# A change to a kernel

A Trainium2 kernel in raw Bass. Each change is traced through the code before it is run; then its result is given, and at the end why.

## The inputs

From the reference program:

~~~python
D_MODEL = 1024
BATCH = 1
SEQ = 256
DEPTH = 2
GRID_W = 64
SSM_WIDTH = D_MODEL
SSM_GROUP = 16
SSM_GROUPS = SSM_WIDTH // SSM_GROUP
SSM_STATE = 64
SSM_DIRS = 2
LOG_STEP_MIN = math.log(1e-3)
LOG_STEP_MAX = math.log(1e-1)
N_HEADS = 16
N_KV_HEADS = 4
HEAD_DIM = D_MODEL // N_HEADS
Q_PER_KV = N_HEADS // N_KV_HEADS
ROPE_AXIS_DIM = HEAD_DIM // 2
ROPE_THETA = 10000.0
ATTN_BLOCK = 128
QKV_WIDTH = (N_HEADS + 2 * N_KV_HEADS) * HEAD_DIM
D_FF = ((8 * D_MODEL // 3 + 127) // 128) * 128
N_EXPERTS = 8
TOP_K = 2
D_FF_EXPERT = 7 * D_MODEL // 2
N_EVEN = (DEPTH + 1) // 2
N_ODD = DEPTH // 2
NORM_EPS = 1e-6
kernel_name = "hybrid_s5_axial_gqa_moe_encoder"
~~~

The reference program's inputs, by name, type and shape:

~~~text
x: float32 [1, 256, 1024]
norm_gains: float32 [2, 4, 1024]
ssm_w_in: float32 [1, 1024, 1024]
ssm_lambda_re: float32 [1, 2, 64, 64]
ssm_lambda_im: float32 [1, 2, 64, 64]
ssm_log_step: float32 [1, 2, 64]
ssm_b_re: float32 [1, 2, 64, 64, 16]
ssm_b_im: float32 [1, 2, 64, 64, 16]
ssm_c_re: float32 [1, 2, 64, 16, 64]
ssm_c_im: float32 [1, 2, 64, 16, 64]
ssm_d: float32 [1, 1024]
ssm_w_glu: float32 [1, 1024, 1024]
ssm_w_out: float32 [1, 1024, 1024]
ffn_w_gate: float32 [1, 1024, 2816]
ffn_w_up: float32 [1, 1024, 2816]
ffn_w_down: float32 [1, 2816, 1024]
attn_w_qkv: float32 [1, 1024, 1536]
attn_q_gain: float32 [1, 64]
attn_k_gain: float32 [1, 64]
attn_w_out: float32 [1, 1024, 1024]
moe_w_router: float32 [1, 1024, 8]
moe_w_gate: float32 [1, 8, 1024, 3584]
moe_w_up: float32 [1, 8, 1024, 3584]
moe_w_down: float32 [1, 8, 3584, 1024]
~~~

## The kernel

This version passes the check below. Parts that the changes do not touch are left out, as marked.

~~~python
import concourse.bass as bass
from concourse import mybir
from contextlib import ExitStack
WIDE = (144, 256)
def hybrid_trunk(nc, x_in, norm_gains, ssm_w_in, ssm_lambda_re, ssm_lambda_im, ssm_log_step,
                 ssm_b_re, ssm_b_im, ssm_c_re, ssm_c_im, ssm_d, ssm_w_glu, ssm_w_out,
                 ffn_w_gate, ffn_w_up, ffn_w_down, attn_w_qkv, attn_q_gain, attn_k_gain,
                 attn_w_out, moe_w_router, moe_w_gate, moe_w_up, moe_w_down,
                 rope_cos, rope_sin, out, stop=99):
    f32, i32 = mybir.dt.float32, mybir.dt.int32
    ALU, ACT, AX = mybir.AluOpType, mybir.ActivationFunctionType, mybir.AxisListType
    MUL, ADD, SUB = ALU.mult, ALU.add, ALU.subtract
    P = 128
    SEQ, D = x_in.shape[1], x_in.shape[2]
    NT, KD = SEQ // P, D // P
    DIRS, GROUPS, ST = ssm_lambda_re.shape[1:]
    GC = D // GROUPS
    CH = P // GC
    NC = SEQ // CH
    GP = GROUPS // 2
    DG = DIRS * GP
    NPOW = CH + 1
    SB = 4
    NB = DG // SB
    EPS = 1e-6
    IW = 256
    ITEM = KD * IW
    SLOTS = 21
    FF_STEPS = ffn_w_gate.shape[2] // IW
    EXP, EFF = moe_w_gate.shape[1], moe_w_gate.shape[3]
    EX_STEPS = EFF // IW
    HALF = EX_STEPS // 2
    QKV = attn_w_qkv.shape[2]
    NH, HD = D // attn_q_gain.shape[1], attn_q_gain.shape[1]
    NKV = (QKV // HD - NH) // 2
    HPK = NH // NKV
    QK = NH + NKV
    assert HALF * 3 == SLOTS and EX_STEPS == 2 * HALF and CH * GC == P and NC * CH == SEQ
    ctx = ExitStack()
    with ctx:
        def sb(name, shape, dt=f32):
            return ctx.enter_context(nc.sbuf_tensor(name, shape, dt))
        sems = {}
        def sg(name):
            if name not in sems:
                sems[name] = ctx.enter_context(nc.semaphore(name))
            return sems[name]
        BIGW = 53056
        FIXED = 448
        fixed = sb("fixed", [P, FIXED])
        cnt_i = sb("cnt_i", [1, EXP], i32)
        BIGW_ = BIGW - FIXED
        with nc.sbuf_tensor("big", [P, BIGW_], f32) as big:
            pass
        with ExitStack() as reuse:
            slot_f = [reuse.enter_context(nc.sbuf_tensor(f"slot{i}", [P, ITEM], f32)) for i in range(SLOTS)]
            ff_f = reuse.enter_context(nc.sbuf_tensor("ff_f", [P, 2048], f32))
# ... lines 58 to 64 left out
        ps = ctx.enter_context(nc.psum_tensor("ps", [P, 8, 512], f32))
        x_scr = nc.dram_tensor("x_scr", (P, NT * D), f32, kind="Internal").ap()
        k_scr = nc.dram_tensor("k_scr", (GROUPS, GC, 15 * GC), f32, kind="Internal").ap()
        def shaped(v, *shape):
            names = "abcd"[:len(shape)]
            return v.rearrange(f"p ({' '.join(names)}) -> p {' '.join(names)}",
                               **{names[i]: shape[i] for i in range(len(shape) - 1)})
        def at(off, *shape):
            n = 1
            for s in shape:
                n *= s
            assert off + n <= BIGW
            v = fixed[:, off - BIGW_:off - BIGW_ + n] if off >= BIGW_ else big[:, off:off + n]
            return v if len(shape) == 1 else shaped(v, *shape)
        TOP = BIGW - 448
# ... lines 80 to 88 left out
        def slot(n):
            return at((n % SLOTS) * ITEM, KD, IW)
        def slot_down(n):
            return at((n % SLOTS) * ITEM, 2, D)
        RA, RDS, RC, REZ, RB = 0, 8192, 20480, 28672, 36864
# ... lines 94 to 99 left out
        w_in = at(RA, 4, KD, IW)
        xbd = at(RA, 2, DG, 2, NC)
        u_grp = at(RB, GROUPS, CH, GC)
        u_tok = at(RA, CH, D)
        w_glu = at(RB, 4, KD, IW)
        w_out0 = at(REZ, 4, KD, IW)
        bbar = at(RDS, 2, DG + 1, GC)
        cP = at(RDS + 2080, 2, DG, GC)
        S_ = at(RDS + 4128, 2, DG, NC)
        bP = at(RDS + 4128, 2, DG, GC)
        pw = at(RDS + 8224, 2, NPOW, DG)
        pd = at(RDS + 9376, 2, NPOW, DG)
        def tmp(n):
            assert n < 27
            return at(RDS + 10528 + 64 * n, DG)
        yg = at(RDS + 4128, GROUPS, NC)
        gT = at(RDS + 4128 + 2048, KD, SEQ)
        mT = hT
        wt = [at(RC + 1024 * i, 2, SB, P) for i in range(2)]
        wm = [at(RC + 2048 + 1024 * i, SB, 2, P) for i in range(2)]
        kall = at(RC, 2, 8, 15, GC)
        kzero = at(RC + 3840, 2, 8, GC)
        mtmp = [at(RC + 5800 + 576 * i, SB * NPOW * GC) for i in range(4)]
        ptmp = [mtmp[2:4], [at(RC + 4100 + 576 * i, SB * NPOW * GC) for i in range(2)]]
        toe = [at(REZ, GROUPS // 2, P), at(RC + 4096, GROUPS // 2, P)]
        g_tok = at(RA, CH, D)
        ec = at(REZ, 2, DG, NC)
        zz = at(REZ + 4096, 2, DG, NC)
        vv = [at(i, 2, SB, NPOW, GC) for i in (N1 + 1024, RB + 3 * ITEM)]
        raw_b = at(RB, 2, P, GC)
        raw_c = at(RB + 4096, 2, GC, P)
        raw_l = at(REZ, 4, P)
        raw_g = at(REZ + 512, P)
        raw_s = at(REZ + 640, 2)
        raw_d = at(REZ + 704, GC)
        raw_dx = at(REZ + 768, CH, GC)
        uc = at(HT, GROUPS, NC)
        ud = at(N1, GROUPS, NC)
        tmp8 = at(N1, GP, NC)
        r8t = at(N1 + 1024 + 1152, GP, NC)
        sig = at(N1, KD, SEQ)
        dcol = at(52352, GROUPS)
        sil = [ff_f[:, 256 * i:256 * i + 256] for i in range(2)]
        hid_lo = [ff_r[:, 1024 + 256 * i:1280 + 256 * i] for i in range(2)]
        hid_f = ff_f[:, 1536:1792]
        hid_hi_r = [ff_r[:, 512 + 256 * i:768 + 256 * i] for i in range(2)]
# ... lines 146 to 159 left out
        UNITS = NT * NH // 2
# ... lines 161 to 191 left out
        SEL_AT = 3
        CHUNKS = EFF // P
        EI = 3 * EX_STEPS
        block = ctx.enter_context(nc.Block())
        w_in_v = [w[0].rearrange("(k p) n -> p k n", p=P) for w in (ssm_w_in, ssm_w_glu, ssm_w_out)]
        def cols(w, j):
            return w.rearrange("(k p) n -> p k n", p=P)[:, :, j * IW:(j + 1) * IW]
        def rows(w, j):
            return w[j * IW:(j + 1) * IW, :].rearrange("(f p) n -> p f n", p=P)
# ... lines 201 to 203 left out
        ITEM_QKV = len(items)
        items += [cols(attn_w_qkv[0], j) for j in range(QKV // IW)]
        ITEM_WO = len(items)
        items += [cols(attn_w_out[0], j) for j in range(D // IW)]
        ITEM_MOE = len(items)
        full = [f"item_in_slot{n}" for n in range(SLOTS)]
        FF_SLOTS = 10
        QKV_HI = (17, 18, 19, 20, 0, 1)
        def raw_slot(n):
            return n % FF_SLOTS if n < ITEM_QKV else (n - ITEM_QKV + 3 if n < ITEM_WO else n - ITEM_WO + 13)
        def hi_slot(n):
            return FF_SLOTS + n % FF_SLOTS if n < ITEM_QKV else (QKV_HI[n - ITEM_QKV] if n < ITEM_WO else n - ITEM_WO + 9)
        def before_hi(n):
            if n < ITEM_QKV:
                return n - FF_SLOTS if n >= FF_SLOTS else None
            return (27, 28, 29, None, 30, 31, 29, 30, 31, 32)[n - ITEM_QKV]
        def down_view(n):
            return n < ITEM_QKV and n % 3 == 2
        def hi_lo(n):
            shape = (2, D) if down_view(n) else (KD, IW)
            return shaped(slot_r[hi_slot(n)][:, :], *shape), shaped(slot_r[raw_slot(n)][:, :], *shape)
        def raw(n):
            return shaped(slot_f[raw_slot(n)][:, :], *((2, D) if down_view(n) else (KD, IW)))
        HT_LO = (None,) + tuple(shaped(v[:, :], KD, SEQ) for v in (nat_r, slot_r[2], slot_r[17]))
        def item_full(n):
            return sg(full[raw_slot(n)]), 16 * sum(raw_slot(k) == raw_slot(n) for k in range(n + 1))
        TR_BANKS = ((0, 1, 2, 3), (4, 5, 6, 7), (0, 1, 6, 7), (0, 1, 2, 3))
        Q_BANKS, K_BANKS = (0, 1, 2, 6), (7, 3)
        def item_read(n):
            if n == ITEM_QKV - 1:
                return sg("mix_done"), 2 * NT
            if n >= ITEM_WO:
                return sg("mix_done"), 3 * NT
            if n < ITEM_QKV:
                return sg("gu_done" if n % 3 < 2 else "down_done"), 2 * (n // 3) + 2
            return sg("proj_done"), NT
        def moe_item_full(e, m):
            earlier = sum(raw_slot(k) == m % SLOTS for k in range(ITEM_MOE))
            return sg(full[m % SLOTS]), 16 * (earlier + m // SLOTS + 1) + 32 * e
        @block.sync
        def _(sp):
# ... lines 245 to 261 left out
            for t in range(NT):
                sp.wait_ge(sg("u_act"), t + 1)
                for s in range(CH):
                    sp.dma_start(u_tok[16 * t:16 * t + 16, s, :], nat[s:P:CH, t, :]).then_inc(sg("u_tok_in"), 16)
            sp.wait_ge(sg("uc_tr"), 4)
            for i in range(3):
                sp.dma_start(w_glu[:, i, :, :], w_in_v[1][:, :, i * IW:(i + 1) * IW]).then_inc(sg(f"mix_w{i}"), 16)
            k_w = k_scr.rearrange("(q j a) s x -> j a s q x", j=SB, a=2)
            for hf in range(2):
# ... lines 271 to 278 left out
                else:
                    sp.wait_ge(sg("y_state"), NB)
                for s in range(CH):
                    sp.dma_start(toe[hf][GC * s:GC * (s + 1), :, :],
# ... lines 283 to 308 left out
            def moe_item(e, m):
                j, kind = divmod(m, 3)
                js = slice(j * IW, (j + 1) * IW)
                if kind < 2:
                    w = (moe_w_gate, moe_w_up)[kind][0, bass.ds(e, 1), :, js].rearrange("e (k p) n -> p (e k) n", p=P)
                    dst = slot(m)
                else:
                    w = moe_w_down[0, bass.ds(e, 1), js, :].rearrange("e (f p) n -> p (e f) n", p=P)
                    dst = slot_down(m)
                sp.dma_start(dst, w).then_inc(sg(full[m % SLOTS]), 16)
            def moe_wait_read(e, m):
                prev = m - SLOTS + (EI if m < SLOTS else 0)
                expert = e - 1 if m < SLOTS else e
                sp.wait_ge(sg("moe_gu" if prev % 3 < 2 else "moe_down"), CHUNKS * expert + 2 * (prev // 3) + 2)
            sp.wait_ge(sg("x_done"), 4)
            sp.dma_start(x_scr[:, :], x.rearrange("p t d -> p (t d)")).then_inc(sg("x_stored"), 16)
            LATE = range(9, 18)
# ... lines 326 to 360 left out
        def _(pool):
            step = [0]
            def link(ins):
                step[0] += 1
                ins.then_inc(sg("pool_step"), 1)
                pool.wait_ge(sg("pool_step"), step[0])
# ... lines 367 to 371 left out
            def rstd_of(n):
                for t in range(NT):
                    pool.wait_ge(sg("ms_ready"), NT * n + t + 1)
                    pool.tensor_tensor(rstd[:, t:t + 1], msq[:, t:t + 1], nhalf[:, 0:1], ALU.pow).then_inc(sg("rstd_ready"), 1)
            def rstd_pair(n):
                for t in range(NT):
                    for i in range(2):
                        pool.wait_ge(sg("ms_ready"), NT * n + 2 * t + i + 1)
                        pool.tensor_tensor(rstd[:, t:t + 1], msq[:, t:t + 1], nhalf[:, 0:1], ALU.pow).then_inc(sg("rstd_ready"), 1)
            rstd_of(0)
            pool.wait_ge(sg("bbar_ready"), 1)
            for b in range(NB):
# ... lines 384 to 388 left out
                for i, (bi, ti) in enumerate(((0, 1), (1, 0))):
                    pool.tensor_tensor(ptmp[b % 2][i][:, 0:SB * P].rearrange("p (g s i) -> p g s i", g=SB, s=CH),
                                       bbar[:, bi, s, :].unsqueeze(2).to_broadcast([P, SB, CH, GC]),
                                       pt[:, ti].rearrange("p s g -> p g s").unsqueeze(3).to_broadcast([P, SB, CH, GC]),
                                       MUL).then_inc(sg("wt_pool"), 1)
                if b >= NB - 8:
                    if b == NB - 8:
                        pool.wait_ge(sg("uc_tr"), 4)
                    z = b - (NB - 8)
                    pool.memset(xbd.rearrange("p r g a c -> p (r g a c)")[:, z * 1024:(z + 1) * 1024], 0.0).then_inc(sg("xbd_zero"), 1)
            for b in range(NB):
                d, q = divmod(b, NB // 2)
                s = slice(SB * b, SB * (b + 1))
                pt = pw[:, :, :, s] if d == 0 else pd[:, :, :, s]
                pool.wait_ge(sg("wt_ready"), NB - 1 + b) if b < 2 else pool.wait_ge(sg("v_ready"), b - 1)
                for i, (ci, ti) in enumerate(((0, 1), (1, 0))):
                    pool.tensor_tensor(ptmp[b % 2][i].rearrange("p (g s i) -> p g s i", g=SB, s=NPOW),
# ... lines 406 to 439 left out
        def _(act):
            step = [0]
            def link(ins):
                step[0] += 1
                ins.then_inc(sg("act_step"), 1)
                act.wait_ge(sg("act_step"), step[0])
            def nat_sq(t, src):
                return nat[:, t, :] if len(src.shape) == 2 else nat[:, t, :].rearrange("p (a b) -> p a b", a=2)
            def sum_squares(t, src):
                act.activation(nat_sq(t, src), src, ACT.Square, accum_out=ssq[:, t:t + 1]).then_inc(sg("ssq_ready"), 1)
            def norm_sums(n, bank):
                for t in range(NT):
                    act.wait_ge(sg("mix_done"), NT * n + t + 1)
                    sum_squares(t, ps[:, bank + 2 * t:bank + 2 * t + 2, :])
                    act.wait_ge(sg("x_done"), NT * n + t + 1)
                    sum_squares(t, x[:, t, :])
            def split(n):
                act.wait_ge(*item_full(n))
                if before_hi(n) is not None:
                    act.wait_ge(*item_read(before_hi(n)))
                act.activation(hi_lo(n)[0], raw(n), ACT.Copy).then_inc(sg("w_hi"), 1)
            def hT_hi(n, banks, gain):
                for b in (0, 2):
                    act.wait_ge(sg("tr_ready" if n < 3 else "oT_tr"), (4 * n if n < 3 else 0) + b + 1)
                    for k in (2 * b, 2 * b + 1):
                        ins = act.activation(hT_r[:, k, :], ps[:, banks[b], (k % 2) * SEQ:(k % 2 + 1) * SEQ], ACT.Copy,
                                             scale=1.0 if gain is None else gcol[:, gain * 8 + k:gain * 8 + k + 1])
                    ins.then_inc(sg("hT_hi"), 1)
            def hT_half(n, gain):
                for b in (0, 2):
                    act.wait_ge(sg("tr_ready"), 4 * n + b + 1)
                    for k in (2 * b, 2 * b + 1):
                        ins = act.activation(hT[:, k, :], ps[:, TR_BANKS[n][b], (k % 2) * SEQ:(k % 2 + 1) * SEQ], ACT.Copy,
                                             scale=1.0 if gain is None else gcol[:, gain * 8 + k:gain * 8 + k + 1])
                    ins.then_inc(sg("hT_ready"), 1)
# ... lines 475 to 477 left out
            act.wait_ge(sg("gain_tr"), 1)
            act.activation(gcol[:, :], ps[:, 7, 0:64], ACT.Copy).then_inc(sg("gcol_ready"), 1)
            act.wait_ge(sg("lam_copied"), 1)
            act.activation(tmp(2), ps[:, 4, 128:192], ACT.Exp).then_inc(sg("step_ready"), 1)
# ... lines 482 to 486 left out
            hT_half(0, 0)
            act.wait_ge(sg("pw_ready"), 1)
            for k in range(NPOW):
                ins = act.activation(pd[:, :, k, :], pw[:, :, CH - k, :], ACT.Copy)
            ins.then_inc(sg("pd_ready"), 1)
            for t in range(NT):
                act.wait_ge(sg("u_mm"), t + 1)
                act.activation(nat_sq(t, ps[:, 2 * t:2 * t + 2, :]), ps[:, 2 * t:2 * t + 2, :], ACT.Copy).then_inc(sg("u_act"), 1)
            for i in range(2):
                act.wait_ge(sg("bc_tr"), 2 * i + 2)
                bank = 5 if i == 0 else 6
                for h in range(2):
                    act.activation(bP[:, i, :, 8 * h:8 * h + 8].rearrange("p g s -> p s g"),
                                   ps[:, 5 + h, :].rearrange("p (s g) -> p s g", g=DG), ACT.Copy).then_inc(sg("bc_out"), 1)
            for i in range(2):
                act.wait_ge(sg("bc_tr"), 4 + 2 * i + 2)
                for h in range(2):
                    act.activation(cP[:, i, :, 8 * h:8 * h + 8].rearrange("p g s -> p s g"),
                                   ps[:, 5 + h, :].rearrange("p (s g) -> p s g", g=DG), ACT.Copy).then_inc(sg("bc_out"), 1)
            act.wait_ge(sg("u_tok_in"), 16 * NT * CH)
            act.wait_ge(sg("bc_tr"), 8)
            act.activation(u_grp[0:NC].rearrange("p g s i -> p s g i"),
                           u_tok[0:NC].rearrange("p s (g i) -> p s g i", i=GC), ACT.Copy).then_inc(sg("u_grp_ready"), 1)
            for b in range(4):
                act.wait_ge(sg("uc_tr"), b + 1)
                act.activation(uc[:, 16 * b:16 * b + 16, :].rearrange("p g c -> p (g c)"), ps[:, b, :], ACT.Copy).then_inc(sg("uc_ready"), 1)
            for b in range(NB):
                if b >= 2:
                    act.wait_ge(sg("s_mm"), b - 1)
                for h in range(2):
                    act.wait_ge(sg("w_tr"), 2 * b + h + 1)
                    act.activation(wm[b % 2][:, 2 * h:2 * h + 2, :, :].rearrange("p g r q -> p (g r q)"),
                                   ps[:, 2 * (b % 2) + h, :], ACT.Copy).then_inc(sg("w_out_act"), 1)
                if b >= 1:
                    act.wait_ge(sg("s_mm"), b)
                    act.activation(S_[:, :, SB * (b - 1):SB * b, :].rearrange("p r g c -> p r (g c)"),
                                   ps[:, 4 + (b - 1) % 2, 0:256].rearrange("p (r x) -> p r x", r=2), ACT.Copy).then_inc(sg("s_out"), 1)
            act.wait_ge(sg("s_mm"), NB)
            act.activation(S_[:, :, SB * (NB - 1):SB * NB, :].rearrange("p r g c -> p r (g c)"),
                           ps[:, 4 + (NB - 1) % 2, 0:256].rearrange("p (r x) -> p r x", r=2), ACT.Copy).then_inc(sg("s_out"), 1)
            def states_placed(d):
                g = slice(GP * d, GP * (d + 1))
                for r in range(2):
                    act.wait_ge(sg("x_nat"), 2 * d + r + 1)
                    for a in range(2):
                        h = slice(64 * a, 64 * a + 64)
                        act.activation(xbd[h, r, g, a, 1:NC], zz[h, r, g, 0:NC - 1], ACT.Copy).then_inc(sg("x_ready"), 1)
            act.wait_ge(sg("xbd_zero"), 8)
            states_placed(0)
            for b in range(NB):
                d, q = divmod(b, NB // 2)
                act.wait_ge(sg("k_mm"), b + 1)
                lo = CH - 1 if d == 0 else 0
                if d == 0:
                    ins = act.activation(kall[:, :, q, CH - 1:15, :],
                                         ps[:, 4 + 2 * (b % 2):6 + 2 * (b % 2), 0:P].rearrange("p a (t o) -> p a t o", o=GC), ACT.Copy)
                else:
                    ins = act.activation(kall[:, :, q, 0:CH - 1, :],
                                         ps[:, 4 + 2 * (b % 2):6 + 2 * (b % 2), 0:(CH - 1) * GC].rearrange("p a (t o) -> p a t o", o=GC), ACT.Copy)
                if d == 1:
                    ins = act.activation(kzero[:, :, q, :],
                                         ps[:, 4 + 2 * (b % 2):6 + 2 * (b % 2), (CH - 1) * GC:CH * GC], ACT.Copy)
                ins.then_inc(sg("k_out"), 1)
                if b == NB // 2 - 1:
                    states_placed(1)
            for b in range(5):
# ... lines 553 to 555 left out
                if b >= 1:
                    for r in range(4 * (b - 1), 4 * b, 2):
                        act.wait_ge(sg("g_tr"), r + 1)
                        act.activation(g_tok[0:NC, :, 64 * r:64 * r + 64].rearrange("c t (g o) -> c g t o", o=GC),
                                       ps[0:NC, 4 + r % 4, :].rearrange("c (g t o) -> c g t o", g=4, t=CH), ACT.Copy).then_inc(sg("g_tok_act"), 1)
            for b in (0, 2):
                act.wait_ge(sg("gT_tr"), b + 1)
                act.activation(gT[:, 2 * b:2 * b + 2, :].rearrange("p k (c t) -> p k t c", t=CH),
                               ps[:, b, :].rearrange("p (k t c) -> p k t c", k=2, t=CH), ACT.Copy).then_inc(sg("gT_ready"), 1)
            for m in range(KD):
                act.wait_ge(sg("glu_mm"), m + 1)
# ... lines 567 to 595 left out
            for t in range(NT):
# ... lines 597 to 599 left out
                act.activation(head_sq, ps[:, 3 * t:3 * t + 3, :].rearrange("p b n -> p (b n)")[:, 0:QK * HD].rearrange("p (h d) -> p h d", d=HD),
                               ACT.Square).then_inc(sg("head_sq"), 1)
                act.activation(qkv[:, t, QK * HD:QKV], ps[:, 3 * t + 2, IW:2 * IW], ACT.Copy).then_inc(sg("v_ready_t"), 1)
            for b in (0, 2):
                act.wait_ge(sg("q_tr"), b + 1)
                act.activation(qT[:, 2 * b:2 * b + 2, :], ps[:, Q_BANKS[b], :].rearrange("p (k n) -> p k n", k=2), ACT.Copy).then_inc(sg("qT_ready"), 1)
            act.wait_ge(sg("k_tr"), 1)
            act.activation(kT[:, 0:2, :], ps[:, K_BANKS[0], :].rearrange("p (k n) -> p k n", k=2), ACT.Copy).then_inc(sg("qT_ready"), 1)
            for u in range(UNITS):
                act.wait_ge(sg("smax_ready"), u + 1)
# ... lines 610 to 622 left out
            def gathered(e, other, count):
                for b in (0, 2):
                    act.wait_ge(sg("gather_mm"), 4 * e + b + 1)
                    ins = act.activation(xg[:, 2 * b:2 * b + 2, :], ps[:, b, :].rearrange("p (k n) -> p k n", k=2), ACT.Copy)
                    if b == 2:
                        ins.then_inc(sg("xg_ready"), 2)
                    else:
                        ins.then_inc(sg(other), count)
            def selection_transposed(e):
                act.wait_ge(sg("selg_tr"), e + 1)
                act.activation(sel_gT.rearrange("p a b n -> p (a b n)"), ps[:, 6, :], ACT.Copy).then_inc(sg("selgT_ready"), 1)
            def expert_narrow(e):
                gathered(e, "yT_ready", 4)
                for s in range(EX_STEPS + 1):
# ... lines 637 to 641 left out
                    if s >= 1:
                        act.wait_ge(sg("hid_tr"), EX_STEPS * e + s)
                        if s >= 3:
                            act.wait_ge(sg("moe_down"), CHUNKS * e + 2 * (s - 2))
                        act.activation(m_hidT[(s - 1) % 2], ps[:, 4 + (s - 1) % 2, 0:SEQ], ACT.Copy).then_inc(sg("hidT_ready"), 1)
                    if s == SEL_AT + 1:
                        selection_transposed(e)
                act.wait_ge(sg("moe_down"), CHUNKS * (e + 1))
                act.activation(y_lo[:, 0:512], ps[:, 2, :], ACT.Copy).then_inc(sg("y_ready"), 2)
            def expert_wide(e):
                gathered(e, "hidT_ready", EX_STEPS)
# ... lines 653 to 660 left out
                for b in (0, 2):
                    act.activation(yT[:, 2 * b:2 * b + 2, :], ps[:, 2 + b, :].rearrange("p (k n) -> p k n", k=2), ACT.Copy).then_inc(sg("yT_ready"), 1)
                act.wait_ge(sg("y_tr"), 2 * e + 1)
                act.activation(y_lo[:, 0:512], ps[:, 6, :], ACT.Copy).then_inc(sg("y_ready"), 1)
                act.wait_ge(sg("y_tr"), 2 * e + 2)
                act.activation(y_hi[:, 0:512], ps[:, 0, :], ACT.Copy).then_inc(sg("y_ready"), 1)
            with act.Fori(0, EXP) as e:
                n = act.value_load(cnt_i[0:1, bass.ds(e, 1)], min_val=0, max_val=SEQ)
# ... lines 669 to 678 left out
        def _(dve):
            step = [0]
            def link(ins):
                step[0] += 1
                ins.then_inc(sg("dve_step"), 1)
                dve.wait_ge(sg("dve_step"), step[0])
            def tt(o, a, b, op):
                link(dve.tensor_tensor(o, a, b, op))
            def mean_square(n, t):
                dve.wait_ge(sg("ssq_ready"), n + 1)
                dve.tensor_scalar(msq[:, t:t + 1], ssq[:, t:t + 1], 1.0 / D, EPS, MUL, ADD).then_inc(sg("ms_ready"), 1)
                dve.wait_ge(sg("rstd_ready"), n + 1)
            def pre_norm(n, t, gain_row=None):
                mean_square(n, t)
                if gain_row is None:
                    dve.tensor_scalar(nat[:, t, :], x[:, t, :], rstd[:, t:t + 1], None, MUL).then_inc(sg("nat_ready"), 1)
                else:
                    dve.scalar_tensor_tensor(nat[:, t, :], x[:, t, :], rstd[:, t:t + 1], gain_row, MUL, MUL).then_inc(sg("nat_ready"), 1)
            def norms(n, bank, gain_row=None):
                for t in range(NT):
                    mean_square(NT + 2 * NT * n + 2 * t, t)
                    dve.wait_ge(sg("post_gain_in"), 16 * (n + 1))
                    link(dve.scalar_tensor_tensor(nat[:, t, :], ps[:, bank + 2 * t:bank + 2 * t + 2, :].rearrange("p a b -> p (a b)"),
                                                  rstd[:, t:t + 1], post_gain[:, :], MUL, MUL))
                    dve.tensor_tensor(x[:, t, :], x[:, t, :], nat[:, t, :], ADD).then_inc(sg("x_done"), 1)
                    dve.wait_ge(sg("x_done"), NT * n + t + 1)
                    pre_norm(NT + 2 * NT * n + 2 * t + 1, t, gain_row)
            def split(n):
                dve.wait_ge(sg("w_hi"), n + 1)
                dve.tensor_tensor(hi_lo(n)[1], raw(n), hi_lo(n)[0], SUB).then_inc(sg("w_lo"), 1)
# ... lines 709 to 722 left out
            def hT_half(n, gain):
                for b in (1, 3):
                    dve.wait_ge(sg("tr_ready"), 4 * n + b + 1)
                    for k in (2 * b, 2 * b + 1):
                        ins = dve.tensor_scalar(hT[:, k, :], ps[:, TR_BANKS[n][b], (k % 2) * SEQ:(k % 2 + 1) * SEQ],
                                                1.0 if gain is None else gcol[:, gain * 8 + k:gain * 8 + k + 1], None, MUL)
                    ins.then_inc(sg("hT_ready"), 1)
# ... lines 730 to 744 left out
            MAGIC = 12582912.0
# ... lines 746 to 749 left out
            PI = 3.1415925
# ... lines 751 to 761 left out
            def cmul(o_re, o_im, a, b, t):
                dve.tensor_tensor(t[0], a[0], b[0], MUL)
                dve.tensor_tensor(t[1], a[1], b[1], MUL)
                dve.tensor_tensor(t[2], a[0], b[1], MUL)
                tt(t[3], a[1], b[0], MUL)
                dve.tensor_tensor(o_re, t[0], t[1], SUB)
                tt(o_im, t[2], t[3], ADD)
# ... lines 769 to 797 left out
                tt(q1, nxt[0], nxt[0], MUL)
                tt(q2, nxt[1], nxt[1], MUL)
                tt(q1, q1, q2, ADD)
                link(dve.tensor_scalar(q1, q1, -0.5, 1.5, MUL, ADD))
                tt(nxt[0], nxt[0], q1, MUL)
                tt(nxt[1], nxt[1], q1, MUL)
                cur = nxt
            dve.wait_ge(sg("d_tr"), 1)
            link(dve.tensor_copy(dcol[:, :], ps[:, 7, 64:128]))
            link(dve.memset(ec[:, 0, :, 0:1], 1.0))
            link(dve.memset(ec[:, 1, :, 0:1], 0.0))
            n = 1
            while n < NC:
                bb = [v.unsqueeze(2).to_broadcast([P, DG, n]) for v in cur]
                t = [at(REZ + 4096 + 1024 * i, DG, n) for i in range(4)]
                cmul(ec[:, 0, :, n:2 * n], ec[:, 1, :, n:2 * n], (ec[:, 0, :, 0:n], ec[:, 1, :, 0:n]), bb, t)
                if 2 * n < NC:
                    nxt = (tmp(21), tmp(22)) if cur[0] is not None and n in (1, 4, 16) else (tmp(23), tmp(24))
                    cmul(nxt[0], nxt[1], cur, cur, q)
                    cur = nxt
                n *= 2
            dve.wait_ge(sg("bc_out"), 4)
            m1 = at(REZ + 4096, DG, GC)
            m2 = at(REZ + 4096 + 1024, DG, GC)
            qb = [v.unsqueeze(2).to_broadcast([P, DG, GC]) for v in (qr, qi)]
            tt(m1, bP[:, 0], qb[0], MUL)
            tt(m2, bP[:, 1], qb[1], MUL)
            tt(bbar[:, 0, 0:DG, :], m1, m2, SUB)
            tt(m1, bP[:, 1], qb[0], MUL)
            tt(m2, bP[:, 0], qb[1], MUL)
            dve.wait_ge(sg("bbar_pad"), 1)
            dve.wait_ge(sg("pd_ready"), 1)
            dve.tensor_tensor(bbar[:, 1, 0:DG, :], m1, m2, ADD).then_inc(sg("bbar_ready"), 1)
            dve.wait_ge(sg("bbar_ready"), 1)
            def build_wt(b):
                d = b // (NB // 2)
                s = slice(SB * b, SB * (b + 1))
                pt = pd[:, :, 1:NPOW, s] if d == 0 else pw[:, :, 0:CH, s]
                v4 = [m[:, 0:SB * P].rearrange("p (g s i) -> p g s i", g=SB, s=CH) for m in mtmp]
                for i in range(2):
                    ins = dve.tensor_tensor(v4[i], bbar[:, i, s, :].unsqueeze(2).to_broadcast([P, SB, CH, GC]),
                                            pt[:, i].rearrange("p s g -> p g s").unsqueeze(3).to_broadcast([P, SB, CH, GC]), MUL)
                link(ins)
# ... lines 841 to 844 left out
                dve.tensor_tensor(wt[b % 2][:, 1].rearrange("p g x -> p (g x)"), ptmp[b % 2][0][:, 0:SB * P], ptmp[b % 2][1][:, 0:SB * P], ADD).then_inc(sg("wt_ready"), 1)
            for b in range(NB):
                build_wt(b)
            m2_, m4_, m8_ = tmp(21), tmp(22), tmp(25)
# ... lines 849 to 851 left out
            def chunk_scan(d, step):
# ... lines 853 to 855 left out
                if step == 0:
                    dve.wait_ge(sg("s_out"), NB // 2 * (d + 1))
                    dve.tensor_tensor(z0, s0, c0, MUL)
                    tt(t8, s1, c1, MUL)
# ... lines 860 to 864 left out
                elif step == 2:
                    link(dve.tensor_copy(r8t[:, :, :], m8_[:, g].unsqueeze(2).to_broadcast([P, GP, NC])))
                    link(dve.memset(r8t[:, :, 0:1], 0.0))
                elif step < 5:
# ... lines 869 to 883 left out
            def k_zero(hf):
                dve.wait_ge(sg("k_out"), NB // 2 + 4 * (hf + 1))
                v = kall[:, :, 4 * hf:4 * hf + 4, CH - 1, :]
                dve.tensor_tensor(v, v, kzero[:, :, 4 * hf:4 * hf + 4, :], ADD).then_inc(sg("k_final"), 1)
            for b in range(NB):
                d = b // (NB // 2)
                s = slice(SB * b, SB * (b + 1))
                pt = pw[:, :, :, s] if d == 0 else pd[:, :, :, s]
# ... lines 892 to 906 left out
            k_zero(1)
            dve.wait_ge(sg("y_state"), NB)
            tt(ud[:, :, :], uc[:, :, :], dcol[:, :].unsqueeze(2).to_broadcast([P, GROUPS, NC]), MUL)
            for b in range(5):
                if b < 4:
# ... lines 912 to 914 left out
                if b >= 1:
                    for r in range(4 * (b - 1) + 1, 4 * b, 2):
                        dve.wait_ge(sg("g_tr"), r + 1)
                        dve.tensor_copy(g_tok[0:NC, :, 64 * r:64 * r + 64].rearrange("c t (g o) -> c g t o", o=GC),
                                        ps[0:NC, 4 + r % 4, :].rearrange("c (g t o) -> c g t o", g=4, t=CH)).then_inc(sg("g_tok_dve"), 1)
            for b in (1, 3):
                dve.wait_ge(sg("gT_tr"), b + 1)
# ... lines 922 to 963 left out
            def finish_heads(q):
                t, h0 = divmod(q, 2)
                dve.wait_ge(sg("probs_ready"), 8 * (q + 1))
                dve.wait_ge(sg("pv_done"), 4 * (q + 1))
                link(dve.reciprocal(prcp[:, 8 * q:8 * q + 8], psum_[:, 8 * q:8 * q + 8]))
                dve.tensor_tensor(o_nat[:, t, h0 * 512:(h0 + 1) * 512].rearrange("p (h d) -> p h d", d=HD),
                                  ps[:, 6 + q % 2, :].rearrange("p (h d) -> p h d", d=HD),
                                  prcp[:, 8 * q:8 * q + 8].unsqueeze(2).to_broadcast([P, 8, HD]), MUL).then_inc(sg("o_ready"), 1)
# ... lines 972 to 1003 left out
            def score_max(u):
                dve.wait_ge(sg("scores_ready"), u + 1)
                link(dve.tensor_reduce(nmax[:, 2 * u:2 * u + 2], ps[:, 2 * (u % 2):2 * (u % 2) + 2, 0:SEQ], AX.X, ALU.max))
                dve.tensor_scalar(nmax[:, 2 * u:2 * u + 2], nmax[:, 2 * u:2 * u + 2], -HD ** -0.5, None, MUL).then_inc(sg("smax_ready"), 1)
# ... lines 1008 to 1047 left out
            def selection(dst, weight, e, sem):
                for t in range(NT):
                    dve.tensor_scalar(dst[:, t, :], iota[:, :], rank[:, t, bass.ds(e, 1)], weight[:, t, bass.ds(e, 1)],
                                      ALU.is_equal, MUL).then_inc(sg(sem), 1)
            selection(sel, chosen, 0, "sel_ready")
            dve.wait_ge(sg("counts_ready"), 1)
            def gathered(e):
                for b in (1, 3):
                    dve.wait_ge(sg("gather_mm"), 4 * e + b + 1)
                    dve.tensor_copy(xg[:, 2 * b:2 * b + 2, :], ps[:, b, :].rearrange("p (k n) -> p k n", k=2)).then_inc(sg("xg_ready"), 1)
            def add_scattered(e):
                for q in range(4):
                    dve.wait_ge(sg("scatter_mm"), 4 * e + q + 1)
                    if q == 0:
                        dve.wait_ge(sg("acc_done"), 4 * e + 1)
                    av = acc[:, :, q * SEQ:(q + 1) * SEQ]
                    dve.tensor_tensor(av, av, ps[:, 4 + q, :].rearrange("p (t n) -> p t n", t=NT), ADD).then_inc(sg("acc_done"), 1)
            def expert_narrow(e, T):
                M = P // T
# ... lines 1067 to 1121 left out
        def _(pe):
            def keep_warm(n, bank=7):
                for _ in range(n):
                    pe.matmul(ps[:, bank, :], ident[:, :], ident[:, :].unsqueeze(1).to_broadcast([P, 4, P]), start=True, stop=True)
            def matmul3(o, stationary, moving, start, stop):
                (ah, al), (bh, bl) = stationary, moving
                pe.matmul(o, ah, bh, start=start, stop=False)
                pe.matmul(o, ah, bl, start=False, stop=False)
                return pe.matmul(o, al, bh, start=False, stop=stop)
            def transposed_nat(n):
                for t in range(NT):
                    pe.wait_ge(sg("nat_ready"), NT * n + t + 1)
                    for k in range(KD):
                        m = pe.transpose(ps[:, TR_BANKS[n][k // 2], (k % 2) * SEQ + t * P:(k % 2) * SEQ + (t + 1) * P],
                                         nat[:, t, k * P:(k + 1) * P], ident[:, :])
                        if t == NT - 1 and k % 2 == 1:
                            m.then_inc(sg("tr_ready"), 1)
# ... lines 1139 to 1149 left out
            pe.transpose(ps[:, 7, 64:128], raw_dx[0:GROUPS, :, :].rearrange("g t o -> g (t o)"), id64).then_inc(sg("d_tr"), 1)
            transposed_nat(0)
            pe.wait_ge(sg("hT_ready"), 4)
            for t in range(NT):
                for i in range(4):
                    if t == 0:
                        pe.wait_ge(sg(f"mix_w{i}"), 16)
                    for k in range(KD):
                        m = pe.matmul(ps[:, 2 * t + i // 2, (i % 2) * IW:(i % 2 + 1) * IW], hT[:, k, t * P:(t + 1) * P],
                                      w_in[:, i, k, :], start=k == 0, stop=k == KD - 1)
                m.then_inc(sg("u_mm"), 1)
            pe.wait_ge(sg("b_in"), 32)
            pe.wait_ge(sg("c_in"), 64)
            for r in range(4):
                if r >= 1:
                    pe.wait_ge(sg("bc_out"), 2 * r)
                for h in range(2):
                    for s in range(8):
                        src = raw_b[0:DG, r, :, 8 * h + s] if r < 2 else raw_c[0:DG, r - 2, 8 * h + s, :]
                        m = pe.transpose(ps[:, 5 + h, 64 * s:64 * s + 64], src, id64)
                    m.then_inc(sg("bc_tr"), 1)
            pe.wait_ge(sg("u_grp_ready"), 1)
            pe.wait_ge(sg("u_act"), 2)
            for b in range(4):
                for g in range(16 * b, 16 * b + 16):
                    m = pe.transpose(ps[:, b, (g % 16) * NC:(g % 16 + 1) * NC],
                                     u_grp[0:NC, g, :, :].rearrange("c s i -> c (s i)"), ident[0:NC, 0:NC])
                m.then_inc(sg("uc_tr"), 1)
            def w_transposes(b):
                pe.wait_ge(sg("wt_ready"), b + 1)
                if b >= 2:
                    pe.wait_ge(sg("w_out_act"), 2 * (b - 1))
                if b == 0:
                    pe.wait_ge(sg("uc_ready"), 4)
                for g in range(SB):
                    for r in range(2):
                        n = 2 * g + r
                        m = pe.transpose(ps[:, 2 * (b % 2) + n // 4, (n % 4) * P:(n % 4 + 1) * P], wt[b % 2][:, r, g, :], ident[:, :])
                    if g % 2 == 1:
                        m.then_inc(sg("w_tr"), 1)
            def s_matmuls(b):
                pe.wait_ge(sg("w_out_act"), 2 * (b + 1))
                if b >= 2:
                    pe.wait_ge(sg("s_out"), b - 1)
                d = b // (NB // 2)
                for g in range(SB):
                    gp = (SB * b + g) % GP
                    for a in range(2):
                        rhs = uc[:, 2 * gp + a, :] if d == 0 else uc[:, 2 * gp + a, ::-1]
                        for r in range(2):
                            m = pe.matmul(ps[64 * a:64 * a + 64, 4 + b % 2, r * P + g * NC:r * P + (g + 1) * NC],
                                          wm[b % 2][:, g, r, 64 * a:64 * a + 64], rhs, start=True, stop=True)
                m.then_inc(sg("s_mm"), 1)
            pe.wait_ge(sg("bc_out"), 8)
            keep_warm(5, 6)
            for b in range(NB):
                w_transposes(b)
                if b >= 1:
                    s_matmuls(b - 1)
            s_matmuls(NB - 1)
            pe.wait_ge(sg("s_out"), NB)
            for b in range(NB):
                d = b // (NB // 2)
                pe.wait_ge(sg("v_ready"), b + 1)
                v = vv[b % 2]
                if b >= 2:
                    pe.wait_ge(sg("k_out"), b - 1)
                k0 = 0 if d == 0 else 1
                if b == 8:
                    keep_warm(5, 4 + 2 * (b % 2))
                for r in range(2):
                    for g in range(SB):
                        dg = SB * b + g
                        for a in range(2):
                            m = pe.matmul(ps[32 * g:32 * g + 32, 4 + 2 * (b % 2) + a, 0:P],
                                          bbar[64 * a:64 * a + 64, r, dg:dg + 2, :].rearrange("p g i -> p (g i)"),
                                          v[64 * a:64 * a + 64, r, g, k0:k0 + CH, :].rearrange("p t o -> p (t o)"),
                                          start=r == 0, stop=r == 1)
                m.then_inc(sg("k_mm"), 1)
                y0 = 1 if d == 0 else 0
                pe.wait_ge(sg("x_ready"), 4 * (d + 1))
                for g in range(SB):
                    dg = SB * b + g
                    gp = dg % GP
                    for r in range(2):
                        rhs = xbd[:, r, dg, :, :] if d == 0 else xbd[:, r, dg, :, ::-1]
                        m = pe.matmul(ps[:, gp // 8, (gp % 8) * 64:(gp % 8 + 1) * 64],
                                      v[:, r, g, y0:y0 + CH, :].rearrange("p t o -> p (t o)"), rhs,
                                      start=(d == 0 and gp % 8 == 0 and r == 0), stop=False, skip_group_check=True)
                m.then_inc(sg("y_state"), 1)
            for b in range(5):
                if b < 4:
                    if b % 2 == 0:
                        pe.wait_ge(sg(f"toe_in{b // 2}"), 16 * CH)
                    for g in range(16 * b, 16 * b + 16):
                        m = pe.matmul(ps[:, b, (g % 16) * NC:(g % 16 + 1) * NC], toe[g // 32][:, g % 32, :], uc[:, g, :],
                                      start=False, stop=True, skip_group_check=True)
                    m.then_inc(sg("y_mm"), 1)
                if b >= 1:
                    pe.wait_ge(sg("gelu"), b)
                    for r in range(4 * (b - 1), 4 * b):
                        if r >= 4:
                            pe.wait_ge(sg("g_tok_act" if r % 2 == 0 else "g_tok_dve"), (r - 4) // 2 + 1)
                        for g in range(4 * r, 4 * r + 4):
                            m = pe.transpose(ps[0:NC, 4 + r % 4, (g % 4) * P:(g % 4 + 1) * P], yg[:, g, :], ident[:, :])
                        m.then_inc(sg("g_tr"), 1)
            pe.wait_ge(sg("g_tok_act"), 8)
            pe.wait_ge(sg("g_tok_dve"), 8)
            for b in range(4):
                for k in (2 * b, 2 * b + 1):
                    for t in range(CH):
                        m = pe.transpose(ps[:, b, (k % 2) * SEQ + t * NC:(k % 2) * SEQ + (t + 1) * NC],
                                         g_tok[0:NC, t, k * P:(k + 1) * P], ident[0:NC, 0:NC])
                m.then_inc(sg("gT_tr"), 1)
            pe.wait_ge(sg("gT_ready"), 4)
# ... lines 1265 to 1286 left out
            def ffn_down(c):
                n = 3 * (c // 2) + 2
                pe.wait_ge(sg("w_lo"), n + 1)
                pe.wait_ge(sg("hid_ready"), c + 1)
                for t in range(NT):
                    for h in range(2):
                        m = matmul3(ps[:, 2 + 2 * t + h, :], [v[:, t * P:(t + 1) * P] for v in (hid_hi_r[c % 2], hid_lo[c % 2])],
                                    [v[:, c % 2, h * 512:(h + 1) * 512] for v in hi_lo(n)], c == 0, c == 2 * FF_STEPS - 1)
                    if c == 2 * FF_STEPS - 1:
                        m.then_inc(sg("mix_done"), 1)
                if c < 2 * FF_STEPS - 1:
                    m.then_inc(sg("down_done"), 1)
# ... lines 1299 to 1323 left out
            for t in range(NT):
                if t == NT - 1:
                    keep_warm(15)
                pe.wait_ge(sg("rope_done"), t + 1)
                for k in range(KD):
# ... lines 1329 to 1339 left out
            def scores(u):
                t, hp = divmod(u, NH // 2)
                if u >= 2:
                    pe.wait_ge(sg("probs_ready"), 2 * (u - 1))
                for h in range(2):
                    m = pe.matmul(ps[:, 2 * (u % 2) + h, 0:SEQ], qT[64 * h:64 * h + 64, hp, t * P:(t + 1) * P],
                                  kT[64 * h:64 * h + 64, 2 * hp // HPK, :], start=True, stop=True)
                m.then_inc(sg("scores_ready"), 1)
            def prob_transposes(u):
                pe.wait_ge(sg("probs_ready"), 2 * (u + 1))
                if u >= 2:
                    pe.wait_ge(sg("probT_ready"), u - 1)
                for h in range(2):
                    for c in range(NT):
                        m = pe.transpose(ps[:, 4 + u % 2, (2 * h + c) * P:(2 * h + c + 1) * P], prob[u % 2][:, h, c * P:(c + 1) * P], ident[:, :])
                m.then_inc(sg("p_tr"), 1)
            def prob_values(u):
                t, hp = divmod(u, NH // 2)
                pe.wait_ge(sg("probT_ready"), u + 1)
                if u % 4 == 0 and u >= 8:
                    pe.wait_ge(sg("o_ready"), u // 4 - 1)
                kv = 2 * hp // HPK
                for h in range(2):
                    for c in range(NT):
                        m = pe.matmul(ps[:, 6 + (u // 4) % 2, (2 * (u % 4) + h) * HD:(2 * (u % 4) + h + 1) * HD], probT[u % 2][:, h, c, :],
                                      qkv[:, c, (QK + kv) * HD:(QK + kv + 1) * HD], start=c == 0, stop=c == NT - 1)
                m.then_inc(sg("pv_done"), 1)
# ... lines 1367 to 1407 left out
            def gather(e, V):
                pe.wait_ge(sg("sel_ready"), NT * (e + 1))
                for b in range(4):
                    for k in (2 * b, 2 * b + 1):
                        for t in range(NT):
                            m = pe.matmul(ps[:, b, (k % 2) * SEQ:(k % 2) * SEQ + V], h_moe[:, t, k * P:(k + 1) * P],
                                          sel[:, t, 0:V], start=t == 0, stop=t == NT - 1)
                    m.then_inc(sg("gather_mm"), 1)
                pe.wait_ge(sg("xg_ready"), 4 * (e + 1))
# ... lines 1417 to 1434 left out
                def down(s):
                    pe.wait_ge(*moe_item_full(e, 3 * s + 2))
                    pe.wait_ge(sg("hidT_ready"), EX_STEPS * e + s + 1)
                    dn = slot_down(3 * s + 2)
                    n = min(D // T, 512)
                    for f in range(2):
                        for j in range(max(T, 2)):
                            o = ps[M * j:M * j + M, 2, 0:n] if T > 1 else ps[:, 2 + j, :]
                            m = pe.matmul(o, m_hidT[s % 2][:, f * M:(f + 1) * M], dn[:, f, j * n:(j + 1) * n],
                                          start=s == 0 and f == 0, stop=s == EX_STEPS - 1 and f == 1)
                    m.then_inc(sg("moe_down"), 2)
# ... lines 1446 to 1481 left out
                def down(c):
                    n = 3 * (c // 2) + 2
                    pe.wait_ge(*moe_item_full(e, n))
                    pe.wait_ge(sg("moe_hid"), CHUNKS * e + c + 1)
                    if c == 0:
                        pe.wait_ge(sg("acc_done"), 4 * e + 1)
                    for k in range(KD):
                        m = pe.matmul(ps[:, 2 + k // 2, (k % 2) * SEQ:(k % 2) * SEQ + V], slot_down(n)[:, c % 2, k * P:(k + 1) * P],
                                      m_hid[c % 2][:, 0:V], start=(c == 0 and k % 2 == 0), stop=c == CHUNKS - 1, skip_group_check=True)
                    m.then_inc(sg("moe_down"), 1)
# ... lines 1492 to 1543 left out
_INS = ("x", "norm_gains", "ssm_w_in", "ssm_lambda_re", "ssm_lambda_im", "ssm_log_step", "ssm_b_re", "ssm_b_im",
# ... lines 1545 to 1547 left out
def rope_tables(seq, axis_dim, grid_w=64, theta=10000.0):
    import numpy as np
    freqs = np.float32(theta) ** (-np.arange(0, axis_dim, 2, dtype=np.float32) / np.float32(axis_dim))
    token = np.arange(seq)
    ang = np.concatenate([(token // grid_w).astype(np.float32)[:, None] * freqs,
                          (token % grid_w).astype(np.float32)[:, None] * freqs], axis=1).astype(np.float32)
    return np.cos(ang).astype(np.float32), np.sin(ang).astype(np.float32)
def build(nc, inputs, stop=99):
    import numpy as np
    arrays = {f"in_{n}": np.ascontiguousarray(inputs[n]) for n in _INS}
    seq, head = arrays["in_x"].shape[1], arrays["in_attn_q_gain"].shape[1]
    arrays["rope_cos"], arrays["rope_sin"] = rope_tables(seq, head // 2)
    args = [nc.dram_tensor(n, a.shape, mybir.dt.from_np(a.dtype), kind="ExternalInput").ap() for n, a in arrays.items()]
    out = nc.dram_tensor("out", arrays["in_x"].shape, mybir.dt.float32, kind="ExternalOutput").ap()
    hybrid_trunk(nc, *args, out, stop)
    return arrays, out
def kernel(**inputs):
    import concourse.bacc as bacc
    from concourse.bass_utils import run_bass_kernel_spmd
    nc = bacc.Bacc("TRN2", target_bir_lowering=False, num_devices=1)
    arrays, _ = build(nc, inputs)
    return run_bass_kernel_spmd(nc, [arrays], core_ids=[0]).results[0]["out"]
~~~

## The check

Each version is built for the chip and then run in the instruction-level simulator with its race detector on. The run must end, and the outputs must be finite and agree with the reference within bounds. A version can fail by a data race, a semaphore race, a deadlock, NaN or inf, wrong values, a read of memory that it has not written, or a refusal by the build. The simulator fills memory that was never written with NaN and refuses most reads of bytes that still belong to an earlier tile. The race detector takes semaphore waits and drains, with what follows from them, as order. Queue order serves between TensorE's matmuls and transposes, except in the row-tile case below; on another engine it does not order a compute instruction's write after an earlier compute instruction's read, whatever the distance. It also counts as data races, when nothing orders them, two engines on one PSUM bank and 32-partition quadrant, reads included; two matmuls from different row tiles of one tiling mode into one bank and quadrant; and two Pool instructions in which different Q7 cores both read or both write the same 16 partitions, the cores being counted from each operand's start partition. A wait on an engine's compute instruction covers its earlier compute instructions. Most reads of SBUF or PSUM bytes last written under another tensor's name are refused, padding included.

## Change 1, to the kernel above

~~~diff
--- before.py
+++ after.py
@@ -1240,6 +1240,8 @@
             for b in range(5):
                 if b < 4:
                     if b % 2 == 0:
+                        if b == 2:
+                            keep_warm(6, 4)
                         pe.wait_ge(sg(f"toe_in{b // 2}"), 16 * CH)
                     for g in range(16 * b, 16 * b + 16):
                         m = pe.matmul(ps[:, b, (g % 16) * NC:(g % 16 + 1) * NC], toe[g // 32][:, g % 32, :], uc[:, g, :],
~~~

### Trace

1. There is one hunk, in the TensorE block, in `for b in range(5)` under `if b < 4: if b % 2 == 0:`. For b == 2 it adds `keep_warm(6, 4)` ahead of `pe.wait_ge(sg("toe_in1"), 16 * CH)`. It touches `ps[:, 4, :]` (PSUM bank 4, all 128 partitions, 512 columns) as output and `ident` as both inputs. No semaphore, tag or shape changes.

2. Operand legality. The body is `pe.matmul(ps[:, bank, :], ident[:, :], ident[:, :].unsqueeze(1).to_broadcast([P, 4, P]), start=True, stop=True)`. The output is 4*128 = 512 fp32, exactly one 2 KiB bank. The same form with bank 4 already occurs at state loop b == 8, where `4 + 2 * (b % 2)` is 4. `ident` has served transposes long before. No operand fault here.

3. Does the new `start=True` disturb the open accumulation in banks 0 to 3? Those groups run with `start=False` in `ps[:, b, ...]` for b = 0..3. The Trainium skill says that a first matmul clears written-bits only in the bank holding its output, over the quadrants it writes. Bank 4 is separate, so the sums for b = 2 and 3 keep their bits. That suspicion closes.

4. Who uses bank 4 in this loop? The sizes are CH = 128/16 = 8 and NC = 256/8 = 32. For b >= 1, TensorE runs `for r in range(4 * (b - 1), 4 * b)` and transposes into `ps[0:NC, 4 + r % 4, ...]`, then `m.then_inc(sg("g_tr"), 1)`. At b = 1, r = 0,1,2,3 fill banks 4,5,6,7, and `g_tr` rises to 1,2,3,4. At b = 2, r = 4 fills bank 4 again, at b = 3 r = 8, at b = 4 r = 12.

5. Who reads them? ScalarE at its b = 1 trip takes r = 0 and 2: `act.wait_ge(sg("g_tr"), r + 1)`, then reads `ps[0:NC, 4 + r % 4, :]` into `g_tok[0:NC, :, 64 * r:...]` and increments `g_tok_act`. For r = 0 that is bank 4, partitions 0..31, all 512 columns. VectorE takes r = 1 and 3, banks 5 and 7.

6. TensorE's order, trip by trip. b = 0: wait `toe_in0`, matmuls into bank 0, `y_mm` = 1. b = 1: matmuls into bank 1, `y_mm` = 2; wait `gelu` >= 1; transposes r = 0..3 with no further wait, because `if r >= 4` is false. b = 2: the added six matmuls into bank 4 come next. Only then come the `toe_in1` wait, the bank 2 matmuls, the `gelu` >= 2 wait and, at r = 4, `pe.wait_ge(sg("g_tok_act"), 1)`.

7. Is the ScalarE read of r = 0 ordered before the added write? The existing guard for reuse of bank 4 is that `g_tok_act` >= 1 wait, which stands after the addition. The last wait before it is `gelu` >= 1, at the head of trip 1's transposes. The read itself needs `g_tr` >= 1, raised by a transpose issued after that wait. Nothing TensorE has already waited for can therefore cover the read. The omitted ScalarE lines 553 to 555 and VectorE lines 912 to 914 cannot alter this, since every TensorE instruction from r = 0 to the addition is printed.

8. Consequence. TensorE may write bank 4, quadrant 0, while ScalarE reads it or before it does. The Trainium skill states that two engines on one bank and quadrant at once collide, with no arbitration by the hardware. If the write lands first, `g_tok` columns 0..63 receive copies of the identity instead of gelu output; that would be finite and wrong.

9. Remaining places. The later r = 4 transposes overwrite bank 4 after the warm matmuls, in queue order on one engine, over the full 512 columns of partitions 0..31, so r = 4 itself has sound data. Bank 4's partitions 32..127 are not read by the `g_tok` copies. No semaphore count moves, so no wait is starved.

10. Weighing. The unordered pair is the added write of `ps[:, 4, :]` against ScalarE's read for r = 0, present on every schedule because no wait separates them. Wrong values would follow from the same pair, but the race detector should report the conflict first. The forecast is a data race on PSUM bank 4.

Verdict before the run: it fails with a data race (chance of passing: 3 in 100).

### Result

The version failed with a data race.

~~~text
PsumBankConflict: PSUM bank conflict (core 0): Activation READ(ps) and the earlier PE WRITE(ps) both use PSUM bank 4, partitions 0-31, and nothing orders them: the earlier instruction is PE instruction #1043 and engine Activation is only synchronized with PE instructions through #1027.
Prior Instruction I-4800 :  PE Matmult out=[dt.float32@ps_set+2048:[[4096, 128], [1, 512]]] in=[dt.float32@fixed_set:[[448, 128], [0, 4], [1, 128]], dt.float32@fixed_set:[[448, 128], [1, 128]]] start_tensor_calc=True stop_tensor_calc=True tile_size=(128, 128) tile_position=(0, 0) 
Current Instruction I-940 : ACT Activation wait:S[g_tr]>=1 out=[dt.float32@big_set:[[52608, 32], [16, 4], [1024, 8], [1, 16]]] in=[dt.float32@ps_set+2048:[[4096, 32], [1, 512]], 0, 1, 0] func=ActivationFunctionType.Copy  update:S[g_tok_act]++1
~~~

## Trying a fix

Step 7 found it: PE #1043 is an added `keep_warm(6, 4)` matmul on bank 4. Activation's `g_tr` >= 1 read, I-940, orders PE only through #1027. The repair must wait for that read's `g_tok_act` increment before the warm matmuls, whose place and bank can stay.

~~~diff
--- before.py
+++ after.py
@@ -1242,4 +1242,5 @@
                     if b % 2 == 0:
                         if b == 2:
+                            pe.wait_ge(sg("g_tok_act"), 1)
                             keep_warm(6, 4)
                         pe.wait_ge(sg(f"toe_in{b // 2}"), 16 * CH)
~~~

The first `g_tok_act` increment comes from the r = 0 read, so all six writes now follow it, and r = 4 follows them in queue order. The new risk is a deadlock: TensorE waits before b = 2's `y_mm`. ScalarE's r = 0 copy needs `g_tr` >= 1, already issued; left-out lines 553 to 555 likely need only `y_mm` 2 by then, also issued. That risk is small. Chance of passing: 94 in 100.

The patched version passed the check.

The pass confirms that one wait, `g_tok_act` >= 1, removes the conflict and brings no deadlock; the patched version was not run on a chip. The patch cures the fault. It gives up the overlap of the six warm matmuls with ScalarE's r = 0 copy and keeps their count, bank and place. The forecast guessed at lines 553 to 555 and said so; the pass shows no deadlock but not what those lines hold.

## Why change 1 failed

The deciding rule, from the Trainium skill and the check's text, is that two engines on one PSUM bank and quadrant need an order. Before the change, the `g_tok_act` wait at r = 4 gave it, ahead of TensorE's next write to bank 4.

A chip could give wrong results: simultaneous access is a collision in which reads mostly return wrong data, and a warm matmul landing first replaces gelu output by the identity (not run).

The trace in hindsight. The forecast was right. Step 7 decided it and holds. The result bears out step 10's ranking, since the detector spoke before any value comparison. Step 7 noted omitted lines but did not lean on them. The wrong values of step 8 would come from the same pair and were not seen in a run; the patched version excludes them, because its warm matmuls wait for ScalarE's r = 0 copy.

To carry over. When warm-up matmuls are inserted into a loop that reuses a PSUM bank, check that some wait covering the bank's last readers precedes the new write on TensorE's queue.
